# A change to a kernel

A Trainium2 kernel in raw Bass. Each change is traced through the code before it is run; then its result is given, and at the end why.

## The inputs

From the reference program:

~~~python
D_MODEL = 1024
BATCH = 1
SEQ = 1024
DEPTH = 1
N_MEM = 256
MLA_HEADS = 8
MLA_NOPE = 64
MLA_ROPE = 32
MLA_V = 64
MLA_Q_RANK = 256
MLA_KV_RANK = 128
MLA_WIDTH = MLA_HEADS * MLA_V
RET_HEADS = 4
RET_DK = 128
RET_DV = 128
RET_CHUNK = 128
RET_WIDTH = RET_HEADS * RET_DV
X_HEADS = 4
X_HEAD_DIM = D_MODEL // X_HEADS
D_FF = 2816
CONV_W = 3
Q_BLOCK = 128
ROPE_THETA = 10000.0
EPS = 1e-6
IN_WIDTH = MLA_Q_RANK + MLA_KV_RANK + MLA_ROPE + 2 * RET_HEADS * RET_DK + 2 * RET_WIDTH + 2 * D_MODEL
kernel_name = "hybrid_mla_retention_gated_block"
_drawn_inputs = setup_inputs
def setup_inputs(seed: int = 0) -> dict:
    key = jax.random.key(seed)
    ks = jax.random.split(key, 32)
    f32 = jnp.float32
    L = DEPTH
    def w(k, shape, fan_in):
        return jax.random.normal(k, shape, f32) * (fan_in ** -0.5)
    def gain(k, shape):
        return 1.0 + 0.05 * jax.random.normal(k, shape, f32)
    x = jax.random.normal(ks[0], (BATCH, SEQ, D_MODEL), f32)
    mem = jax.random.normal(ks[1], (BATCH, N_MEM, D_MODEL), f32)
    positions = jnp.broadcast_to(jnp.arange(SEQ, dtype=jnp.int32)[None, :], (BATCH, SEQ))
    return {
        "x": x,
        "mem": mem,
        "positions": positions,
        "g_mix": gain(ks[2], (L, D_MODEL)),
        "w_in": w(ks[3], (L, D_MODEL, IN_WIDTH), D_MODEL),
        "b_gate": 0.01 * jax.random.normal(ks[4], (L, 2 * D_MODEL), f32),
        "g_q_lat": gain(ks[5], (L, MLA_Q_RANK)),
        "w_uq": w(ks[6], (L, MLA_Q_RANK, MLA_HEADS * (MLA_NOPE + MLA_ROPE)), MLA_Q_RANK),
        "g_kv_lat": gain(ks[7], (L, MLA_KV_RANK)),
        "w_ukv": w(ks[8], (L, MLA_KV_RANK, MLA_HEADS * (MLA_NOPE + MLA_V)), MLA_KV_RANK),
        "w_proj_mla": w(ks[9], (L, MLA_WIDTH, D_MODEL), MLA_WIDTH),
        "g_ret": gain(ks[10], (L, RET_WIDTH)),
        "w_proj_ret": w(ks[11], (L, RET_WIDTH, D_MODEL), RET_WIDTH),
        "w_out": w(ks[12], (L, D_MODEL, D_MODEL), D_MODEL),
        "g_cross": gain(ks[13], (L, D_MODEL)),
        "g_mem": gain(ks[14], (L, D_MODEL)),
        "w_xq": w(ks[15], (L, D_MODEL, D_MODEL), D_MODEL),
        "w_xkv": w(ks[16], (L, D_MODEL, 2 * D_MODEL), D_MODEL),
        "w_xo": w(ks[17], (L, D_MODEL, D_MODEL), D_MODEL),
        "g_ffn": gain(ks[18], (L, D_MODEL)),
        "w_up": w(ks[19], (L, D_MODEL, 2 * D_FF), D_MODEL),
        "w_conv": w(ks[20], (L, CONV_W, 2 * D_FF), CONV_W),
        "b_conv": 0.01 * jax.random.normal(ks[21], (L, 2 * D_FF), f32),
        "w_down": w(ks[22], (L, D_FF, D_MODEL), D_FF),
        "g_final": gain(ks[23], (D_MODEL,)),
    }
def setup_inputs(seed=0):
    import zlib
    import numpy as np
    out = dict(_drawn_inputs(seed))
    spreads = {}
    factors = {'b_gate': 8.0,
     'g_q_lat': 8.0,
     'g_kv_lat': 8.0,
     'g_ret': 3.153,
     'g_cross': 8.0,
     'g_mem': 6.977,
     'b_conv': 51.949,
     'g_ffn': 8.0}
    for name, (base, spread) in spreads.items():
        noise = np.random.default_rng([zlib.crc32(name.encode()), seed]).standard_normal(out[name].shape)
        drawn = base * np.exp(spread * noise) if base else spread * noise
        out[name] = __import__('jax').numpy.asarray(drawn.astype(out[name].dtype))
    for name, factor in factors.items():
        out[name] = (out[name] * factor).astype(out[name].dtype)
    return out
~~~

## The kernel

This version passes the check below. Parts that the changes do not touch are left out, as marked.

~~~python
import numpy as np
import concourse.bass as bass
from concourse import mybir
from contextlib import ExitStack
D = 1024
T = 1024
P = 128
H2 = 512
KB = D // P
NT = T // P
CH = H2 // P
NMEM = 256
MB = NMEM // P
RH = 4
RDK = 128
MH = 8
NOPE, ROPE, DV = 64, 32, 64
QK = NOPE + ROPE
QR, KVR = 256, 128
# ... lines 20 to 23 left out
FGROUPS = (6, 6, 6, 4)
# ... lines 25 to 36 left out
SLOTS = 4
RAWS = 2
# ... lines 39 to 46 left out
def starts(sizes):
    at, n = {}, 0
    for name, size in sizes:
        at[name] = n
        n += size
    return at, n
SLAB0, FF_SLAB0 = starts((("ret", 4 * RH), ("ga", KB), ("gr", 2 * KB), ("lat", 4), ("mla", 4), ("mix", KB // 2),
                          ("out", KB), ("xq", KB), ("xkv", 2 * KB), ("xo", KB)))
NSLAB = FF_SLAB0 + sum(2 * g + KB for g in FGROUPS)
assert NSLAB % SLOTS == 0 and all(v % SLOTS == 0 for v in SLAB0.values())
USE0, FF_USE0 = starts((("ret", 4 * RH), ("ga", KB), ("gr", 2 * KB), ("lat", 4), ("qrow", NT), ("vrow", NT // 2),
                        ("xt", NT), ("mix", KB), ("out", KB), ("xq", KB), ("xkv", KB), ("xa", 2 * XH), ("xo", KB)))
# ... lines 59 to 66 left out
def build(nc, x, mem, pos, slabs, small, const, out):
# ... lines 68 to 82 left out
    with ctx:
# ... lines 84 to 87 left out
        raw = sb("raw", [P, RAWS, 1024])
        wh = sb("wh", [P, SLOTS, 1024], f32r)
        wl = sb("wl", [P, SLOTS, 1024], f32r)
# ... lines 91 to 101 left out
        ps = ctx.enter_context(nc.psum_tensor("ps", [P, 8, H2], f32))
# ... lines 103 to 133 left out
        g0h, g0l, g1h, g1l = place(32, [("g0h", [P, KB, H2], 1), ("g0l", [P, KB, H2], 1),
                                        ("g1h", [P, KB, H2], 1), ("g1l", [P, KB, H2], 1)])
# ... lines 136 to 140 left out
        mkh, mkl, mvh, mvl = place(32, [("mkh", [P, KB, NMEM], 1), ("mkl", [P, KB, NMEM], 1),
                                        ("mvh", [P, MB, D], 1), ("mvl", [P, MB, D], 1)])
        mth, mtl, vT = place(64, [("mth", [P, KB, NMEM], 1), ("mtl", [P, KB, NMEM], 1),
                                  ("vT", [P, 2, NMEM], 0)])
        pr, xph, xpl = place(64, [("pr", [P, 2, CH, NMEM], 0), ("xph", [P, 2, MB * H2], 1),
                                  ("xpl", [P, 2, MB * H2], 1)])
        (hF,) = place(32, [("hF", [P, KB, T], 0)])
        f0h, f0l = place(64, [("f0h", [P, KB, H2], 1), ("f0l", [P, KB, H2], 1)])
        f1h, f1l = place(0, [("f1h", [P, KB, H2], 1), ("f1l", [P, KB, H2], 1)])
        (hs,) = place(148, [("hs", [P, 2, T], 0)])
        (rbF,) = place(157, [("rbF", [P, 2, H2], 0)])
        fah, fal, z, ya, yb = place(96, [("fah", [P, 6, T], 1), ("fal", [P, 6, T], 1), ("z", [P, T + 2], 0),
                                         ("ya", [P, T], 0), ("yb", [P, T], 0)])
        (yo,) = place(0, [("yo", [P, KB, T], 0)])
        acc2, sq2, ach2, acl2, orows, rs8 = place(64, [
            ("acc2", [P, 2, H2], 0), ("sq2", [P, 2, H2], 0), ("ach2", [P, 2, H2], 1), ("acl2", [P, 2, H2], 1),
            ("orows", [P, 2, D], 0), ("rs8", [P, NT, 2], 0)])
        ident = cn[:, CN0["ident"]:CN0["ident"] + P]
        tri = cn[:, CN0["tri"]:CN0["tri"] + P]
        def col(t, at, i):
            return t[:, at + i:at + i + 1] if isinstance(i, int) else t[:, ds(at + i, 1)]
        def smc(name, i=0):
            return col(sm, SM0[name], i)
        def cnc(name, i=0):
            return col(cn, CN0[name], i)
        def blk(t, i, lo=0, hi=T):
            return t[:, i, lo:hi] if isinstance(i, int) else t[:, ds(i, 1), lo:hi].rearrange("p a n -> p (a n)")
        def half(b):
            return slice(b * H2, (b + 1) * H2)
        s_ga = nc.dram_tensor("s_ga", (KB, P, T), f32, kind="Internal").ap()
        s_mr = nc.dram_tensor("s_mr", (KB, P, T), f32, kind="Internal").ap()
        s_h = nc.dram_tensor("s_h", (KB, P, T), f32, kind="Internal").ap()
# ... lines 173 to 179 stand in the diff
                     "r_hi r_lo y_t gn_st var std yn_done yT_t yg_done y_hi y_lo "
                     "g_st0 g_st1 m_st0 m_st1 "
                     "l_e l_ss l_std l_rc l_c l_hi l_lo k_row k_r1 k_r2 k_T k_hi k_lo "
                     "q_r1 q_rope v_evh o_hi o_lo aux_t aux_hi aux_lo m_s m_mx m_neg m_exp m_ptt m_pth m_ptl "
                     "m_pv m_ri xt_ld0 xt_ld1 xt_ld2 xt_ld3 sa_ld0 sa_ld1 mr_ld0 mr_ld1 mix_m mix_hi mix_lo "
                     "o_gh o_gl o_sq o_ac o_z ac_h ac_l ss_t ss_s rb_r g1_h g1_l h_sp "
                     "xq_h xq_l mm_ld mm_sq mm_st mm_rc mm_n mm_t mm_hi mm_lo kv_h vT_t mv_h mv_l "
                     "xa_s xa_m xa_n xa_e xa_r xa_p xa_t xa_h xa_l xo_h hs_ld0 hs_ld1 "
                     "c_y0 c_y c_s c_g c_hi c_lo c_zp o_y out_st0 out_st1").split():
            S[name] = sem(name)
        d_done, d_free = (S["done0"], S["done1"]), (S["free0"], S["free1"])
        block = ctx.enter_context(nc.Block())
        @block.sync
        def _(sp):
            for t in range(NT):
                sp.dma_start(xs[:, t, :], x[t * P:(t + 1) * P, :]).then_inc(S[f"x_ld{t}"], 16)
                if t == CH - 1:
                    sp.dma_start(cn[:, :], const).then_inc(S["par"], 16)
                    sp.dma_start(sm[:, :], small).then_inc(S["par"], 16)
                    sp.dma_start(posi[:, :], pos).then_inc(S["par"], 16)
                    for j in range(RAWS):
                        sp.dma_start(raw[:, j, :], slabs[j]).then_inc(S[f"ld{j}"], 16)
            for j in range(RAWS, SLOTS):
                sp.wait_ge(S["w_ready"], j - RAWS + 1)
                sp.dma_start(raw[:, j % RAWS, :], slabs[j]).then_inc(S[f"ld{j % RAWS}"], 16)
            with sp.Fori(1, NSLAB // SLOTS) as i:
                for j in range(SLOTS):
                    sp.wait_ge(S["w_ready"], SLOTS * i + (j - RAWS + 1))
# ... lines 208 to 228 stand in the diff
                l = pe.matmul(o, lh, rh, start=start, stop=False)
                if freed:
                    l.then_inc(S["w_used"], freed)
                if extra:
                    extra()
                pe.matmul(o, lh, rl, start=False, stop=False)
                return pe.matmul(o, ll, rh, start=False, stop=stop)
# ... lines 236 to 247 stand in the diff
                    if between[b]:
                        between[b]()
            def dense_late(j, s, u, nk, act, ready):
                pe.wait_ge(S["w_ready"], s + 1)
                for ks in (range(nk - 1), (nk - 1,)):
                    for b in range(2):
                        for k in ks:
                            if k == 0:
                                pe.wait_ge(d_free[b], u)
                            ready(k, b)
                            l = mm3(ps[:, b, :], *wslot(j, k), *act(k, b), k == 0, k == nk - 1, int(b == k == 0))
                        if nk - 1 in ks:
                            l.then_inc(d_done[b], 1)
            def of(h, l):
                return lambda k, b: (h[:, k, half(b)], l[:, k, half(b)])
            pe.wait_ge(S["par"], 48)
            for n in range(2 * KB):
                b, k = n // KB, n % KB
                if k == 0:
                    pe.wait_ge(S["x_row"], CH * (b + 1))
                if n >= 6:
                    pe.wait_ge(S["xT_lo"], n - 5)
                for j in range(CH):
                    l = pe.transpose(ps[:, 2 + n % 6, j * P:(j + 1) * P], xs[:, CH * b + j, k * P:(k + 1) * P], ident)
                l.then_inc(S["xT_t"], 1)
            def rows_qk(h, u):
                w = 2 * h + u
                pe.wait_ge(d_free[u], 4 * h + 2)
                at_least(pe, S["qk_lo"], w)
                for bank, zz in ((2, zq), (3, zk)):
                    for j in range(CH):
# ... lines 279 to 327 left out
            def between(h, last=False):
                first = isinstance(h, int) and h == 0
                old = (lambda f, u: None) if first else (lambda f, u: f(h - 1, u))
# ... lines 331 to 337 left out
            for j, pair in enumerate(between(0)):
                dense(j, j, j, KB, of(uh, ul), between=pair, freed=int(j > 0))
            with pe.Fori(1, RH) as h:
                for j, pair in enumerate(between(h)):
                    dense(j, 4 * h + j, 4 * h + j, KB, of(uh, ul), between=pair)
            for j, pair in enumerate(between(RH, last=True)):
                dense(j, SLAB0["ga"] + j, USE0["ga"] + j, KB, of(uh, ul), between=pair)
            with pe.Fori(1, KB // 4) as i:
                for j in range(4):
                    dense(j, SLAB0["ga"] + 4 * i + j, USE0["ga"] + 4 * i + j, KB, of(uh, ul))
            pe.wait_ge(S["y_lo"], 2 * RH)
            with pe.Fori(0, KB // 2) as i:
                for j in range(4):
                    s, u = SLAB0["gr"] + 4 * i + j, USE0["gr"] + 4 * i + j
                    if j % 2 == 0:
                        dense(j, s, u, KB, of(uh, ul))
                    else:
                        dense(j, s, u, RH, of(yth, ytl))
            for j in range(4):
                dense(j, SLAB0["lat"] + j, USE0["lat"] + j, KB, of(uh, ul), m=(ROPE if j == 3 else P),
                      width=(ROPE if j == 3 else P))
# ... lines 359 to 373 left out
            for j in range(QB):
                pe.wait_ge(S["w_ready"], SLAB0["mla"] + j + 1)
            HW = MH // 2 * QK
            for t in range(NT):
                for b in range(2):
                    pe.wait_ge(d_free[b], USE0["qrow"] + t)
                    for k in range(QB):
                        l = mm3(ps[:, b, 0:HW], cqh[:, k, t * P:(t + 1) * P], cql[:, k, t * P:(t + 1) * P],
                                wh[:, k, b * HW:(b + 1) * HW], wl[:, k, b * HW:(b + 1) * HW], k == 0, k == QB - 1,
                                freed=int(t == b == k == 0))
                    l.then_inc(d_done[b], 1)
# ... lines 385 to 390 left out
            for j in range(2):
                pe.wait_ge(S["w_ready"], SLAB0["mla"] + QB + j + 1)
            for t in range(NT):
                b = t % 2
                pe.wait_ge(d_free[b], USE0["vrow"] + t // 2)
                l = mm3(ps[:, b, :], ckh[:, t * P:(t + 1) * P], ckl[:, t * P:(t + 1) * P], wh[:, 3, 0:MH * DV],
                        wl[:, 3, 0:MH * DV], True, True, freed=(QB if t == 0 else 0))
                l.then_inc(d_done[b], 1)
            def aux(h, n):
# ... lines 400 to 405 left out
                if n < 2:
                    l = mm3(ps[0:NOPE, 0, :], wh[:, 2, h * NOPE:(h + 1) * NOPE], wl[:, 2, h * NOPE:(h + 1) * NOPE],
                            ckh[:, half(b)], ckl[:, half(b)], True, True)
                else:
                    if h == 0 and n == 2:
                        pe.wait_ge(S["q_rope"], NT)
                    for j in range(CH):
                        l = pe.transpose(ps[0:QK, 0, j * P:(j + 1) * P], qrow[:, CH * b + j, h * QK:(h + 1) * QK],
                                         ident)
                        if (h, n, j) == (MH - 1, 2, 0):
                            l.then_inc(S["w_used"], 2)
# ... lines 417 to 484 left out
                    m_scores(w + 2)
                if w and w % CH == 0:
                    m_pv(w // CH - 1)
            m_pv(2 * MH - 1)
            for t in range(NT):
                pe.wait_ge(S[f"xt_ld{t % XR}"], 16 * (t // XR + 1))
                for b in range(2):
                    if t == 0:
                        pe.wait_ge(S["aux_lo"], len(BANK0))
                    else:
                        pe.wait_ge(d_free[b], USE0["xt"] + t)
                    for j in range(CH):
                        k = CH * b + j
                        l = pe.transpose(ps[:, b, j * P:(j + 1) * P], xtile[:, t % XR, k * P:(k + 1) * P], ident)
                    l.then_inc(d_done[b], 1)
            pe.wait_ge(S["o_lo"], 2 * RH)
            for j in range(KB // 2):
                for m in range(2):
                    dense(j, SLAB0["mix"] + j, USE0["mix"] + 2 * j + m, RH, of(oth, otl), width=2 * P, at=m * P,
                          first=(m == 0), freed=int(j > 0))
            dense_late(0, SLAB0["out"], USE0["out"], KB, of(mih, mil),
                       lambda k, b: pe.wait_ge(S["mix_lo"], 2 * k + b + 1))
            for j in range(1, 4):
                dense(j, SLAB0["out"] + j, USE0["out"] + j, KB, of(mih, mil))
            with pe.Fori(1, KB // 4) as i:
                for j in range(4):
                    dense(j, SLAB0["out"] + 4 * i + j, USE0["out"] + 4 * i + j, KB, of(mih, mil))
            def sums(n):
                pe.wait_ge(S["ac_l"], n + 1)
                for b in range(2):
                    pe.matmul(ps[:, 2 + b, :], ones_r[:, :], ach[:, b, :], start=True, stop=False)
                    l = pe.matmul(ps[:, 2 + b, :], ones_r[:, :], acl[:, b, :], start=False, stop=True)
# ... lines 517 to 525 stand in the diff
                for j in range(4):
                    dense(j, SLAB0["xq"] + 4 * i + j, USE0["xq"] + 4 * i + j, KB, halves(g0h, g0l, g1h, g1l))
            pe.wait_ge(S["mm_n"], MB)
            for n in range(KB // 2):
                for k in range(2):
                    for r in range(MB):
                        l = pe.transpose(ps[:, 4 + n, (2 * k + r) * P:(2 * k + r + 1) * P],
                                         mrow[:, r, (2 * n + k) * P:(2 * n + k + 1) * P], ident)
                l.then_inc(S["mm_t"], 1)
            pe.wait_ge(S["mm_lo"], KB)
            def mem_out(i, j, base):
                s = SLAB0["xkv"] + base + 4 * i + j
                b = j % 2
                pe.wait_ge(S["w_ready"], s + 1)
                pe.wait_ge(d_free[b], USE0["xkv"] + base // 2 + 2 * i + j // 2)
                for k in range(KB):
                    l = mm3(ps[:, b, 0:NMEM], *wslot(j, k), mth[:, k, :], mtl[:, k, :], k == 0, k == KB - 1,
                            freed=int(k == 0))
                l.then_inc(d_done[b], 1)
            with pe.Fori(0, 2) as i:
                for j in range(4):
                    mem_out(i, j, 0)
            def value_rows(m, b):
                pe.wait_ge(d_free[b], USE0["xkv"] + (KB + m) // 2 + 1)
                at_least(pe, S["mv_l"], m)
                for r in range(MB):
                    l = pe.transpose(ps[:, 4, r * P:(r + 1) * P], vT[:, b, r * P:(r + 1) * P], ident)
                l.then_inc(S["vT_t"], 1)
            for i in range(2):
                for j in range(4):
                    mem_out(i, j, KB)
                    m = 4 * i + j
                    if m:
                        value_rows(m - 1, (m - 1) % 2)
            def xa_s(v):
                j, b = divmod(v, 2)
                at_least(pe, S["xa_e"], v - 1)
                for t in range(CH):
                    bank = 2 + t // 2 if v % 2 == 0 else 4 + t // 2
                    c = (t % 2) * NMEM
                    q = slice(b * H2 + t * P, b * H2 + (t + 1) * P)
                    for k in range(2):
                        l = mm3(ps[:, bank, c:c + NMEM], xqh[:, 2 * j + k, q], xql[:, 2 * j + k, q],
                                mkh[:, 2 * j + k, :], mkl[:, 2 * j + k, :], k == 0, k == 1)
# ... lines 570 to 576 left out
                l.then_inc(S["xa_t"], 1)
            def xa_pv(v):
                j = v // 2
                pe.wait_ge(S["xa_l"], v + 1)
                if v == 0:
                    pe.wait_ge(S["mv_l"], KB)
                for b in range(2):
                    pe.wait_ge(d_free[b], USE0["xa"] + v)
                    for k in range(MB):
                        c = slice(j * XD + b * P, j * XD + (b + 1) * P)
                        l = mm3(ps[:, b, :], mvh[:, k, c], mvl[:, k, c], xph[:, v % 2, k * H2:(k + 1) * H2],
                                xpl[:, v % 2, k * H2:(k + 1) * H2], k == 0, k == MB - 1)
                    l.then_inc(d_done[b], 1)
            pe.wait_ge(S["xq_l"], 2 * KB)
            for b in range(2):
                pe.wait_ge(d_free[b], USE0["xkv"] + KB)
            xa_s(0)
            value_rows(KB - 1, (KB - 1) % 2)
            pe.wait_ge(S["mv_l"], KB)
            for v in range(2 * XH):
                if v + 1 < 2 * XH:
                    xa_s(v + 1)
                xa_t(v)
                if v:
                    xa_pv(v - 1)
            xa_pv(2 * XH - 1)
            for b in range(2):
                pe.wait_ge(d_free[b], USE0["xo"])
            with pe.Fori(0, KB // 4) as i:
                for j in range(4):
                    dense(j, SLAB0["xo"] + 4 * i + j, USE0["xo"] + 4 * i + j, KB, of(xqh, xql))
            s, u, blocks = FF_SLAB0, FF_USE0, 0
# ... lines 609 to 617 stand in the diff
                with pe.Fori(n0, G // 2) as i:
                    for j in range(4):
                        dense(j, s + 4 * i + j, u + 4 * i + j, KB, halves(f0h, f0l, f1h, f1l))
                s, u, blocks = s + 2 * G, u + 2 * G, blocks + G
                dense_late(0, s, u, G, of(fah, fal),
                           lambda k, b: pe.wait_ge(S["c_lo"], 2 * (blocks - G + k) + b + 1))
                for j in range(1, 4):
                    dense(j, s + j, u + j, G, of(fah, fal))
                with pe.Fori(1, KB // 4) as i:
                    for j in range(4):
                        dense(j, s + 4 * i + j, u + 4 * i + j, G, of(fah, fal))
                s, u = s + KB, u + KB
            pe.wait_ge(S["o_y"], 2 * KB)
            for t in range(NT):
                for b in range(2):
                    pe.wait_ge(d_free[b], FIN_USE0 + t)
                    for j in range(CH):
                        l = pe.transpose(ps[:, b, j * P:(j + 1) * P], yo[:, CH * b + j, t * P:(t + 1) * P], ident)
                    l.then_inc(d_done[b], 1)
                if t == 0:
                    pe.wait_ge(S["ac_l"], 3)
                    for r in range(NT):
                        b, c = r // CH, slice(r % CH * P, (r % CH + 1) * P)
                        pe.matmul(ps[:, 2, 2 * r:2 * r + 2], ach2[:, b, c], ones_r[:, 0:2], start=True, stop=False)
                        l = pe.matmul(ps[:, 2, 2 * r:2 * r + 2], acl2[:, b, c], ones_r[:, 0:2], start=False,
                                      stop=True)
                    l.then_inc(S["ss_t"], 1)
        @block.scalar
        def _(act):
            def copy(o, i, **kw):
                return act.activation(o, i, ACT.Copy, **kw)
            for t in range(NT):
# ... lines 650 to 652 left out
                if t % CH == CH - 1:
                    b = t // CH
                    act.wait_ge(S["x_sq"], t + 1)
                    if b == 0:
                        act.wait_ge(S["par"], 48)
                    act.activation(rst_x[:, CH * b:CH * (b + 1)], ssq[:, CH * b:CH * (b + 1)], ACT.Sqrt,
                                   scale=1.0 / D, bias=cnc("eps")).then_inc(S["x_std"], 1)
            for n in range(2 * KB):
                b, k = n // KB, n % KB
                act.wait_ge(S["xT_t"], n + 1)
                copy(uh[:, k, half(b)], ps[:, 2 + n % 6, :], scale=smc("g_mix", k)).then_inc(S["xT_hi"], 1)
# ... lines 664 to 667 left out
            def evac(h, j, b):
                act.wait_ge(d_done[b], 4 * h + j + 1)
# ... lines 670 to 672 left out
                else:
                    copy((zq, zk, zv)[j][:, half(b)], ps[:, b, :]).then_inc(d_free[b], 1)
            def kr_hi(h, u):
                act.wait_ge(S["rot"], 2 * h + u + 1)
                copy(krh[:, :], rk[:, :]).then_inc(S["kr_hi"], 1)
            def qk_hi(h, u):
                act.wait_ge(S["t_qk"], 2 * h + u + 1)
                copy(qth[:, :], ps[:, 2, :])
                copy(kth[:, :], ps[:, 3, :]).then_inc(S["qk_hi"], 1)
            def v_hi(h, u):
                act.wait_ge(S["rows_v"], 2 * h + u + 1)
                copy(vh[:, :], ps[:, 4, :]).then_inc(S["v_hi"], 1)
            def s_hi(h, u):
                act.wait_ge(S["s_m"], 2 * h + u + 1)
                copy(sh[:, :], t2[:, :]).then_inc(S["s_hi"], 1)
            def r_hi(h, u):
                act.wait_ge(S["r_st"], (CH + 1) * (2 * h + u + 1))
                copy(rsh[:, :], rst[:, 0:CH, :].rearrange("p a n -> p (a n)")).then_inc(S["r_hi"], 1)
# ... lines 691 to 693 left out
            def y_hi(h, u):
                act.wait_ge(S["yg_done"], 2 * h + u + 1)
                apart(act, h)
                copy(blk(yth, h, u * H2, (u + 1) * H2), t1[:, :]).then_inc(S["y_hi"], 1)
# ... lines 698 to 723 left out
            with act.Fori(1, RH) as h:
                order(h, lambda j, b: evac(h, j, b))
            def gate_a(m, b, p):
                act.wait_ge(d_done[b], USE0["ga"] + m + 1)
# ... lines 728 to 741 left out
            def gate_r(i, first):
                for p in range(2):
                    m = 2 * i + p
                    for b in range(2):
                        act.wait_ge(d_done[b], USE0["gr"] + 2 * m + 1)
                        if not first:
# ... lines 748 to 755 left out
            with act.Fori(1, KB // 2) as i:
# ... lines 757 to 759 left out
            for j in range(4):
                for b in range(2):
                    act.wait_ge(d_done[b], USE0["lat"] + j + 1)
                    if j < QB:
                        copy(cqh[:, j, half(b)], ps[:, b, :], scale=smc("g_q_lat", j))
                        act.activation(lz[:, j, half(b)], ps[:, b, :], ACT.Square).then_inc(S["l_e"], 1)
                    elif j == QB:
                        copy(lz[:, j, half(b)], ps[:, b, :])
                        act.activation(lsq[:, half(b)], ps[:, b, :], ACT.Square).then_inc(d_free[b], 1)
                    else:
                        copy(zkr[:, half(b)], ps[0:ROPE, b, :]).then_inc(d_free[b], 1)
# ... lines 771 to 778 left out
            for t in range(NT):
                for b in range(2):
                    act.wait_ge(d_done[b], USE0["qrow"] + t + 1)
                    copy(qrow[:, t, b * HW:(b + 1) * HW], ps[:, b, 0:HW], scale=lrq[:, t, 0:1]).then_inc(
                        d_free[b], 1)
                if t == 1:
                    for b in range(2):
                        act.wait_ge(S["l_c"], b + 1)
                        copy(ckh[:, half(b)], lz[:, QB, half(b)]).then_inc(S["l_hi"], 1)
            R = slice(NOPE, QK)
            for b in range(2):
                act.wait_ge(S["k_T"], b + 1)
                for p in range(2):
                    copy(kbh[R, p, half(b)], ps[R, 6 + b, :]).then_inc(S["k_hi"], 1)
            for t in range(NT):
                act.wait_ge(d_done[t % 2], USE0["vrow"] + t // 2 + 1)
                copy(vrh[:, t, :], ps[:, t % 2, :]).then_inc(S["v_evh"], 1)
            def aux_hi(h, n):
                act.wait_ge(S["aux_t"], USE_OF["aux", h, n] + 1)
                b = n % 2
                if n < 2:
                    copy(kbh[0:NOPE, h % 2, half(b)], ps[0:NOPE, 0, :]).then_inc(S["aux_hi"], 1)
                else:
                    copy(mqh[0:QK, b, :], ps[0:QK, 0, :]).then_inc(S["aux_hi"], 1)
            def m_sum(g):
# ... lines 804 to 806 left out
                copy(oT[r, h // 2, half(b)], ps[r, 0, :]).then_inc(S["aux_hi"], 1)
            def o_hi(fb, b):
                act.wait_ge(S["aux_lo"], USE_OF["sum", 4 * fb + 2 + b] + 1)
                copy(oth[:, fb, half(b)], oT[:, fb, half(b)]).then_inc(S["o_hi"], 1)
# ... lines 811 to 820 left out
            def m_pth(w):
                i, g = UNITS[w][1], w // CH
                at_least(act, S["m_pv"], g - 1)
                for n in range(i // CH + 1):
# ... lines 825 to 827 left out
                    copy((p1h if g % 2 else p0h)[:, c0:c1, i % CH * P:(i % CH + 1) * P],
# ... lines 829 to 852 left out
            for t in range(NT):
                for b in range(2):
                    act.wait_ge(d_done[b], USE0["xt"] + t + 1)
                    copy(hT[:, CH * b:CH * (b + 1), t * P:(t + 1) * P],
# ... lines 857 to 864 left out
            for m in range(KB):
                for b in range(2):
                    act.wait_ge(S["mix_m"], 2 * m + b + 1)
                    copy(mih[:, m, half(b)], sab[:, m % 2, half(b)]).then_inc(S["mix_hi"], 1)
# ... lines 869 to 873 left out
            def square(n, m, b, u, h_, sq_, gh=None, gname=None):
                act.wait_ge(d_free[b], u + m + 1)
                if not isinstance(m, int) or m > 0 or n > 0:
                    act.wait_ge(S["o_ac"], 2 * KB * n + 2 * m + b - 1)
                apart(act, m)
                act.activation(sq_[:, b, :], blk(h_, m, b * H2, (b + 1) * H2), ACT.Square).then_inc(S["o_sq"], 1)
                if gh is not None and b == 0:
                    copy(blk(gh, m, 0, H2), blk(h_, m, 0, H2), scale=smc(gname, m)).then_inc(S["o_gh"], 1)
            def acc_hi(n, acc_, ach_):
                act.wait_ge(S["o_ac"], 2 * KB * (n + 1))
                copy(ach_[:, :, :], acc_[:, :, :]).then_inc(S["ac_h"], 1)
            def rms(n, out_):
                act.wait_ge(S["ss_t"], n + 1)
                act.activation(out_[:, :, :], ps[:, 2:4, :], ACT.Sqrt, scale=1.0 / D,
                               bias=cnc("eps")).then_inc(S["ss_s"], 1)
            def out_block(m):
                for b in range(2):
                    square(0, m, b, USE0["out"], hT, sq, g0h, "g_cross")
                act.dma_start(row(s_h, m), blk(hT, m)).then_inc(S["h_sp"], 16)
            out_block(0)
            with act.Fori(1, KB) as m:
                out_block(m)
            acc_hi(0, acc, ach)
            act.wait_ge(d_done[1], USE0["out"] + KB)
            for m in range(KB):
                copy(g1h[:, m, :], hT[:, m, H2:T], scale=smc("g_cross", m)).then_inc(S["g1_h"], 1)
            rms(0, rbc)
            act.wait_ge(S["h_sp"], 16 * KB)
            act.wait_ge(S["mm_ld"], 16)
            act.wait_ge(S["rb_r"], 1)
            for r in range(MB):
                at_least(act, S["mm_sq"], r)
                act.activation(sq[:, :, :].rearrange("p a n -> p (a n)"), mrow[:, r, :], ACT.Square,
# ... lines 907 to 926 stand in the diff
                     ps[:, 4, 0:NMEM].rearrange("p (r n) -> p r n", r=MB)).then_inc(S["mv_h"], 1)
            for m in range(KB):
                b = m % 2
# ... lines 930 to 935 stand in the diff
                act.wait_ge(S["xa_n"], v + 1)
                at_least(act, S["xa_t"], v - 1)
                for t in range(CH):
                    bank = 2 + t // 2 if v % 2 == 0 else 4 + t // 2
                    c = (t % 2) * NMEM
                    l = act.activation(pr[:, v % 2, t, :], ps[:, bank, c:c + NMEM], ACT.Exp, scale=XD ** -0.5,
                                       bias=aneg[:, v % 2, t:t + 1], accum_out=asum[:, v % 2, t:t + 1])
                l.then_inc(S["xa_e"], 1)
            def xa_hi(v):
                act.wait_ge(S["xa_t"], v + 1)
                copy(xph[:, v % 2, :], ps[:, 6:8, :].rearrange("p a n -> p (a n)")).then_inc(S["xa_h"], 1)
            def xo_hi(v):
                j, u = divmod(v, 2)
                for b in range(2):
                    act.wait_ge(d_done[b], USE0["xa"] + v + 1)
                    copy(xqh[:, 2 * j + b, half(u)], ps[:, b, :]).then_inc(S["xo_h"], 1)
            xa_exp(0)
            v_turned(KB - 1)
            for m in range(2):
                act.dma_start(hs[:, m, :], s_h[m]).then_inc(S[f"hs_ld{m}"], 16)
            for v in range(2 * XH):
                xa_hi(v)
                if v + 1 < 2 * XH:
                    xa_exp(v + 1)
                if v:
                    xo_hi(v - 1)
            xo_hi(2 * XH - 1)
            for m in range(KB):
                for b in range(2):
                    square(1, m, b, USE0["xo"], hF, sq, f0h, "g_ffn")
                if m + 2 < KB:
                    act.dma_start(hs[:, m % 2, :], s_h[m + 2]).then_inc(S[f"hs_ld{m % 2}"], 16)
            acc_hi(1, acc, ach)
            act.wait_ge(d_done[1], USE0["xo"] + KB)
            for m in range(KB):
                copy(f1h[:, m, :], hF[:, m, H2:T], scale=smc("g_ffn", m)).then_inc(S["g1_h"], 1)
            rms(1, rbF)
            def channels(c, i, u):
# ... lines 974 to 989 left out
                for b in range(2):
                    act.wait_ge(S["c_g"], 2 * c + b + 1)
                    apart(act, i)
                    copy(blk(fah, i, b * H2, (b + 1) * H2), yb[:, half(b)]).then_inc(S["c_hi"], 1)
            c0, u = 0, FF_USE0
            for g, G in enumerate(FGROUPS):
                if g == 0:
                    channels(0, 0, FF_USE0)
                with act.Fori(int(g == 0), G) as i:
                    channels(c0 + i, i, u + 2 * i)
                c0, u = c0 + G, u + 2 * G + KB
            with act.Fori(0, KB) as m:
                for b in range(2):
                    square(2, m, b, FIN_USE0 - KB, hF, sq2)
                    copy(blk(yo, m, b * H2, (b + 1) * H2), blk(hF, m, b * H2, (b + 1) * H2),
# ... lines 1005 to 1010 left out
            for t in range(NT):
                act.wait_ge(d_done[0], FIN_USE0 + t + 1)
                if t >= 2:
                    act.wait_ge(S[f"out_st{t % 2}"], 16 * (t // 2))
                copy(orows[:, t % 2, 0:H2], ps[:, 0, :], scale=rs8[:, t, 0:1]).then_inc(d_free[0], 1)
# ... lines 1016 to 1021 left out
        def _(dve):
            def lo(o, full, h_):
                return dve.tensor_tensor(o, full, h_.bitcast(f32), ALU.subtract)
            def stt(o, a, s_, b_, op0, op1):
                return dve.scalar_tensor_tensor(out=o, in0=a, scalar=s_, in1=b_, op0=op0, op1=op1)
            dve.wait_ge(S["par"], 48)
# ... lines 1028 to 1038 left out
            for n in range(2 * KB):
                b, k = n // KB, n % KB
                dve.wait_ge(S["xT_hi"], n + 1)
                stt(ul[:, k, half(b)], ps[:, 2 + n % 6, :], smc("g_mix", k), uh[:, k, half(b)].bitcast(f32), ALU.mult,
                    ALU.subtract).then_inc(S["xT_lo"], 1)
# ... lines 1044 to 1064 left out
            def rotate(h, u):
# ... lines 1066 to 1073 left out
                for n, (bank, dst, f, ta, tb) in enumerate(((2, rq, "xi", t1, t2), (3, rk, "zeta", t3, t4))):
# ... lines 1075 to 1084 left out
                    dve.tensor_tensor(o[:, :, 0, :], a_[:, 0], b_[:, 0], ALU.subtract)
# ... lines 1086 to 1121 left out
            def norm_y(h, u):
# ... lines 1123 to 1135 left out
                for j in range(CH):
                    l = dve.tensor_scalar(yn[:, j * P:(j + 1) * P], ps[:, 6, j * P:(j + 1) * P], mvv[:, j, 0:1],
                                          rsd[:, 1, j:j + 1], ALU.subtract, ALU.mult)
                l.then_inc(S["yn_done"], 1)
            def gate_y(h, u):
# ... lines 1141 to 1147 left out
                lo(blk(ytl, h, u * H2, (u + 1) * H2), t1[:, :], blk(yth, h, u * H2, (u + 1) * H2)).then_inc(
# ... lines 1149 to 1173 left out
            with dve.Fori(1, RH) as h:
                order(h)
            order(RH, last=True)
            def mul_r(i, first):
                for p in range(2):
                    m = 2 * i + p
                    for b in range(2):
                        dve.wait_ge(d_done[b], USE0["gr"] + 2 * m + 2)
                        dve.wait_ge(d_free[b], USE0["gr"] + 2 * m + 1)
                        if not first:
# ... lines 1184 to 1187 left out
            with dve.Fori(1, KB // 2) as i:
# ... lines 1189 to 1192 left out
            for n in range(2 * QB):
                j, b = divmod(n, 2)
                dve.wait_ge(S["l_e"], n + 1)
                stt(cql[:, j, half(b)], ps[:, b, :], smc("g_q_lat", j), cqh[:, j, half(b)].bitcast(f32), ALU.mult,
                    ALU.subtract).then_inc(d_free[b], 1)
# ... lines 1198 to 1214 left out
            dve.tensor_tensor(krow[:, :, NOPE:NOPE + R16], k1[:, :, 0, :], k2[:, :, 0, :], ALU.subtract).then_inc(
# ... lines 1216 to 1218 left out
            for t in range(NT):
# ... lines 1220 to 1231 left out
                dve.tensor_tensor(x1, qr1[:, :, 0:R16], qr2[:, :, 0:R16], ALU.subtract)
# ... lines 1233 to 1266 left out
            def m_ptl(w):
                i, g = UNITS[w][1], w // CH
                for n in range(i // CH + 1):
                    q = PIECE0[w] + n
                    c0, c1 = CH * n, min(CH * (n + 1), i + 1)
                    at = (slice(None), slice(c0, c1), slice(i % CH * P, (i % CH + 1) * P))
                    dve.wait_ge(S["m_pth"], q + 1)
                    lo((p1l if g % 2 else p0l)[at],
                       ps[:, 6 + q % 2, 0:(c1 - c0) * P].rearrange("p (a n) -> p a n", n=P),
                       (p1h if g % 2 else p0h)[at]).then_inc(S["m_ptl"], 1)
# ... lines 1277 to 1311 left out
            for m in range(KB):
                dve.wait_ge(S[f"sa_ld{m % 2}"], 16 * (m // 2 + 1))
                dve.wait_ge(S[f"mr_ld{m % 2}"], 16 * (m // 2 + 1))
                for b in range(2):
                    a_ = sab[:, m % 2, half(b)]
                    dve.wait_ge(d_done[b], USE0["mix"] + m + 1)
# ... lines 1318 to 1322 left out
            def resid(n, m, u, h_, res, acc_, sq_, gh=None, gl=None, gname=None):
                for b in range(2):
                    dve.wait_ge(d_done[b], u)
                    hb = blk(h_, m, b * H2, (b + 1) * H2)
                    dve.tensor_tensor(hb, ps[:, b, :], res(b), ALU.add).then_inc(d_free[b], 1)
                    q = 2 * KB * n + 2 * m + b
                    if gh is not None and b == 0:
                        dve.wait_ge(S["o_gh"], KB * n + m + 1)
                        stt(blk(gl, m, 0, H2), hb, smc(gname, m), blk(gh, m, 0, H2).bitcast(f32), ALU.mult,
                            ALU.subtract).then_inc(S["o_gl"], 1)
# ... lines 1333 to 1341 left out
            def g1_lo(n, h_, gh, gl, gname):
                for m in range(KB):
                    dve.wait_ge(S["g1_h"], KB * n + m + 1)
                    stt(gl[:, m, :], h_[:, m, H2:T], smc(gname, m), gh[:, m, :].bitcast(f32), ALU.mult,
                        ALU.subtract).then_inc(S["g1_l"], 1)
            def h0_block(m):
                resid(0, m, USE0["out"] + m + 1, hT, lambda b: blk(hT, m, b * H2, (b + 1) * H2), acc, sq, g0h, g0l,
# ... lines 1349 to 1351 left out
            with dve.Fori(1, KB) as m:
                h0_block(m)
            acc_lo(0, acc, ach, acl)
            g1_lo(0, hT, g1h, g1l, "g_cross")
# ... lines 1356 to 1364 left out
            with dve.Fori(0, KB) as m:
                for b in range(2):
                    dve.wait_ge(d_done[b], USE0["xq"] + m + 1)
# ... lines 1368 to 1370 left out
                    lo(blk(xql, m, b * H2, (b + 1) * H2), xf[:, b, :], blk(xqh, m, b * H2, (b + 1) * H2)).then_inc(
                        S["xq_l"], 1)
            for k in range(KB):
                dve.wait_ge(S["mm_hi"], 2 * (k // 2) + 2)
                c = (k % 2) * NMEM
                stt(mtl[:, k, :], ps[:, 4 + k // 2, c:c + NMEM], smc("g_mem", k), mth[:, k, :].bitcast(f32), ALU.mult,
                    ALU.subtract).then_inc(S["mm_lo"], 1)
            with dve.Fori(0, KB // 2) as i:
                for b in range(2):
                    dve.wait_ge(S["kv_h"], 2 * i + b + 1)
                    lo(blk(mkl, 2 * i + b, 0, NMEM), ps[:, b, 0:NMEM], blk(mkh, 2 * i + b, 0, NMEM)).then_inc(
                        d_free[b], 1)
            def v_turned(m):
                dve.wait_ge(S["mv_h"], m + 1)
                lo(mvl[:, :, m * P:(m + 1) * P], ps[:, 4, 0:NMEM].rearrange("p (r n) -> p r n", r=MB),
# ... lines 1386 to 1430 left out
            for m in range(KB):
                dve.wait_ge(S[f"hs_ld{m % 2}"], 16 * (m // 2 + 1))
                resid(1, m, USE0["xo"] + m + 1, hF, lambda b: hs[:, m % 2, half(b)], acc, sq, f0h, f0l, "g_ffn")
            acc_lo(1, acc, ach, acl)
            g1_lo(1, hF, f1h, f1l, "g_ffn")
# ... lines 1436 to 1440 left out
            def channels(c, i, u):
                def conv(x_, b):
                    q = 4 * c + 2 * x_ + b
                    y = (yb if x_ else ya)[:, half(b)]
                    dve.wait_ge(d_done[b], u + x_ + 1)
# ... lines 1446 to 1464 left out
                for b in range(2):
                    y = yb[:, half(b)]
                    dve.wait_ge(S["c_hi"], 2 * c + b + 1)
                    lo(blk(fal, i, b * H2, (b + 1) * H2), y, blk(fah, i, b * H2, (b + 1) * H2)).then_inc(S["c_lo"], 1)
            c0, u = 0, FF_USE0
            for g, G in enumerate(FGROUPS):
                if g == 0:
                    channels(0, 0, u)
                with dve.Fori(int(g == 0), G) as i:
                    channels(c0 + i, i, u + 2 * i)
                c0, u = c0 + G, u + 2 * G
                if g < len(FGROUPS) - 1:
                    with dve.Fori(0, KB) as m:
                        for b in range(2):
                            hb = blk(hF, m, b * H2, (b + 1) * H2)
                            dve.wait_ge(d_done[b], u + m + 1)
                            dve.tensor_tensor(hb, ps[:, b, :], hb, ALU.add).then_inc(d_free[b], 1)
                else:
                    dve.wait_ge(d_done[0], u + 1)
                    clear(2, acc2)
                    with dve.Fori(0, KB) as m:
                        resid(2, m, u + m + 1, hF, lambda b: blk(hF, m, b * H2, (b + 1) * H2), acc2, sq2)
# ... lines 1487 to 1491 left out
            for t in range(NT):
                dve.wait_ge(d_done[1], FIN_USE0 + t + 1)
# ... lines 1494 to 1497 left out
def weight_slabs(w_in, w_uq, w_ukv, w_proj_mla, w_proj_ret, w_out, w_xq, w_xkv, w_xo, w_up, w_down):
    out = np.zeros((NSLAB, P, 1024), np.float32)
# ... lines 1500 to 1505 left out
    def cols(w, m, width=P):
        return w[:, m * width:(m + 1) * width]
# ... lines 1508 to 1519 left out
    kv = w_ukv.reshape(KVR, MH, NOPE + DV)
    put(kv[:, :, :NOPE].reshape(KVR, -1))
    put(kv[:, :, NOPE:].reshape(KVR, -1))
# ... lines 1523 to 1535 left out
    assert n == NSLAB
# ... lines 1537 to 1571 left out
~~~

## The check

Each version is built for the chip and then run in the instruction-level simulator with its race detector on. The run must end, and the outputs must be finite and agree with the reference within bounds. A version can fail by a data race, a semaphore race, a deadlock, NaN or inf, wrong values, a read of memory that it has not written, or a refusal by the build. The simulator fills memory that was never written with NaN and refuses most reads of bytes that still belong to an earlier tile.

## Change 1, to the kernel above

~~~diff
--- before.py
+++ after.py
@@ -173,7 +173,7 @@
         def row(t, i):
             return t[i] if isinstance(i, int) else t[ds(i, 1)].rearrange("a p n -> (a p) n")
         S = {}
-        for name in ("ld0 ld1 w_hi w_ready w_used par done0 done1 free0 free1 "
+        for name in ("ld0 ld1 w_hi w_kv_hi w_ready w_used par done0 done1 free0 free1 "
                      "x_ld0 x_ld1 x_ld2 x_ld3 x_ld4 x_ld5 x_ld6 x_ld7 x_sq x_std x_rs x_row xT_t xT_hi xT_lo "
                      "cst angs sinr sins "
                      "rows_qk rot_t rot t_qk qk_hi qk_lo kr_hi kr_lo rows_v v_hi v_lo s_t s_m s_hi s_lo kv_t r_st gn_rc "
@@ -208,21 +208,28 @@
                     sp.dma_start(raw[:, j % RAWS, :], row(slabs, SLOTS * i + j)).then_inc(S[f"ld{j % RAWS}"], 16)
         @block.gpsimd
         def _(pool):
-            def split(i, j):
+            def split(i, j, made=0, both=True):
                 s = SLOTS * i + j
+                if not both:
+                    pool.wait_ge(S["w_kv_hi"], s - SLAB0["xkv"] + 1)
+                    pool.tensor_tensor(wl[:, j, :], raw[:, j % RAWS, :], wh[:, j, :].bitcast(f32),
+                                       ALU.subtract).then_inc(S["w_ready"], 1)
+                    return
                 pool.wait_ge(S[f"ld{j % RAWS}"], 16 * (SLOTS // RAWS * i + j // RAWS + 1))
                 if not isinstance(i, int) or i > 0:
                     pool.wait_ge(S["w_used"], SLOTS * (i - 1) + j + 1)
                 apart(pool, i)
                 pool.tensor_scalar(wh[:, j, :], raw[:, j % RAWS, :], 1.0, None, ALU.mult).then_inc(S["w_hi"], 1)
-                pool.wait_ge(S["w_hi"], s + 1)
+                pool.wait_ge(S["w_hi"], s - made + 1)
                 pool.tensor_tensor(wl[:, j, :], raw[:, j % RAWS, :], wh[:, j, :].bitcast(f32),
                                    ALU.subtract).then_inc(S["w_ready"], 1)
             for j in range(SLOTS):
                 split(0, j)
-            with pool.Fori(1, NSLAB // SLOTS) as i:
-                for j in range(SLOTS):
-                    split(i, j)
+            kv, xo = SLAB0["xkv"] // SLOTS, SLAB0["xo"] // SLOTS
+            for a, b, made, both in ((1, kv, 0, True), (kv, xo, 0, False), (xo, NSLAB // SLOTS, 2 * KB, True)):
+                with pool.Fori(a, b) as i:
+                    for j in range(SLOTS):
+                        split(i, j, made, both)
         @block.tensor
         def _(pe):
             def mm3(o, lh, ll, rh, rl, start, stop, freed=0, extra=None):
@@ -236,12 +243,15 @@
             def wslot(j, k, n=P, at=0, width=None):
                 c = k * (width or n) + at
                 return wh[:, j, c:c + n], wl[:, j, c:c + n]
-            def dense(j, s, u, nk, act, width=P, at=0, m=P, freed=1, first=True, between=(None, None)):
+            def dense(j, s, u, nk, act, width=P, at=0, m=P, freed=1, first=True, between=(None, None),
+                      ready=None):
                 if first:
                     pe.wait_ge(S["w_ready"], s + 1)
                 for b in range(2):
                     at_least(pe, d_free[b], u)
                     for k in range(nk):
+                        if ready:
+                            ready(k, b)
                         l = mm3(ps[0:m, b, :], *wslot(j, k, m, at, width), *act(k, b), k == 0, k == nk - 1,
                                 freed if first and b == k == 0 else 0)
                     l.then_inc(d_done[b], 1)
@@ -517,9 +527,8 @@
                 l.then_inc(S["ss_t"], 1)
             def halves(h0, l0, h1, l1):
                 return lambda k, b: (h0[:, k, :], l0[:, k, :]) if b == 0 else (h1[:, k, :], l1[:, k, :])
-            pe.wait_ge(S["o_gl"], KB)
-            dense(0, SLAB0["xq"], USE0["xq"], KB, halves(g0h, g0l, g1h, g1l),
-                  between=(lambda: (sums(0), pe.wait_ge(S["g1_l"], KB)), None))
+            dense(0, SLAB0["xq"], USE0["xq"], KB, halves(g0h, g0l, g1h, g1l), between=(lambda: sums(0), None),
+                  ready=lambda k, b: pe.wait_ge(S["g1_l"] if b else S["o_gl"], k + 1))
             for j in range(1, 4):
                 dense(j, SLAB0["xq"] + j, USE0["xq"] + j, KB, halves(g0h, g0l, g1h, g1l))
             with pe.Fori(1, KB // 4) as i:
@@ -609,9 +618,8 @@
             for g, G in enumerate(FGROUPS):
                 n0 = 0
                 if g == 0:
-                    pe.wait_ge(S["o_gl"], 2 * KB)
-                    dense(0, s, u, KB, halves(f0h, f0l, f1h, f1l),
-                          between=(lambda: (sums(1), pe.wait_ge(S["g1_l"], 2 * KB)), None))
+                    dense(0, s, u, KB, halves(f0h, f0l, f1h, f1l), between=(lambda: sums(1), None),
+                          ready=lambda k, b: pe.wait_ge(S["g1_l"] if b else S["o_gl"], KB + k + 1))
                     for j in range(1, 4):
                         dense(j, s + j, u + j, KB, halves(f0h, f0l, f1h, f1l))
                     n0 = 1
@@ -907,20 +915,34 @@
                                accum_out=mst[:, 0, r:r + 1]).then_inc(S["mm_sq"], 1)
             act.wait_ge(S["mm_sq"], MB)
             act.activation(mst[:, 1, :], mst[:, 0, :], ACT.Sqrt, scale=1.0 / D, bias=cnc("eps")).then_inc(S["mm_st"], 1)
-            with act.Fori(0, KB) as m:
+            def slab_hi(n, j):
+                s = SLAB0["xkv"] + n + j
+                act.wait_ge(S[f"ld{j % RAWS}"], 16 // RAWS * (s - j % RAWS) + 16)
+                act.wait_ge(S["w_used"], s - SLOTS + 1)
+                copy(wh[:, j % SLOTS, :], raw[:, j % RAWS, :]).then_inc(S["w_kv_hi"], 1)
+            def xq_block(m):
                 for b in range(2):
                     act.wait_ge(d_free[b], USE0["xq"] + m + 1)
                     apart(act, m)
                     copy(blk(xqh, m, b * H2, (b + 1) * H2), xf[:, b, :]).then_inc(S["xq_h"], 1)
+            with act.Fori(0, KB - SLOTS) as m:
+                xq_block(m)
+            for j in range(SLOTS):
+                xq_block(KB - SLOTS + j)
+                if j < SLOTS - 1:
+                    slab_hi(0, j)
             for k in range(KB):
                 act.wait_ge(S["mm_t"], k // 2 + 1)
                 c = (k % 2) * NMEM
                 copy(mth[:, k, :], ps[:, 4 + k // 2, c:c + NMEM], scale=smc("g_mem", k)).then_inc(S["mm_hi"], 1)
-            with act.Fori(0, KB // 2) as i:
-                for b in range(2):
-                    act.wait_ge(d_done[b], USE0["xkv"] + i + 1)
+            slab_hi(0, SLOTS - 1)
+            with act.Fori(0, KB // SLOTS) as i:
+                for j in range(SLOTS):
+                    b = j % 2
+                    act.wait_ge(d_done[b], USE0["xkv"] + 2 * i + j // 2 + 1)
                     apart(act, i)
-                    copy(blk(mkh, 2 * i + b, 0, NMEM), ps[:, b, 0:NMEM]).then_inc(S["kv_h"], 1)
+                    copy(blk(mkh, SLOTS * i + j, 0, NMEM), ps[:, b, 0:NMEM]).then_inc(S["kv_h"], 1)
+                    slab_hi(SLOTS * (i + 1), j)
             def v_turned(m):
                 act.wait_ge(S["vT_t"], m + 1)
                 copy(mvh[:, :, m * P:(m + 1) * P],
@@ -930,6 +952,8 @@
                 act.wait_ge(d_done[b], USE0["xkv"] + KB // 2 + m // 2 + 1)
                 at_least(act, S["vT_t"], m - 1)
                 copy(vT[:, b, :], ps[:, b, 0:NMEM]).then_inc(d_free[b], 1)
+                if m < SLOTS:
+                    slab_hi(KB + SLOTS, m)
                 if m:
                     v_turned(m - 1)
             def xa_exp(v):
~~~

### Trace

1. Hunks in order.
 - Semaphore list: adds `w_kv_hi`.
 - Pool: `split` gains `made` and `both`. With `both=False` it skips the `ld`/`w_used` waits and the `wh` write. The loop is cut into three ranges.
 - `dense`: gains `ready`, called before each `mm3`.
 - First `xq` block: whole waits on `o_gl`, `g1_l` become per-k waits.
 - First FFN block: the same, offset KB.
 - ACT: `slab_hi` writes `wh` from `raw` for the xkv slabs. It is placed among `xq_block`, the `mth` copies and the `mkh` loop, which now runs 2 trips of 4.
 - ACT value loop: `slab_hi(KB + SLOTS, m)` for m<4.

2. Numbers. `SLAB0`: ret 0, ga 16, gr 24, lat 40, mla 44, mix 48, out 52, xq 60, xkv 68, xo 84; FF 92; NSLAB = 92+44+32 = 168. So `kv` = 17, `xo` = 21, end 42. Pool ranges are 1..16, 17..20 and 21..41, covering every slab from 4 to 167 once. ACT calls give n=0 (68–71), n=4 (72–75), n=8 (76–79), n=12 (80–83): 16 slabs in order, matching `2 * KB` for `made`.

3. Do the counts agree? Pool at s=68 waits `w_kv_hi` >= 1, at s=83 >= 16; ACT makes exactly 16. At s=84 pool waits `w_hi` >= 84-16+1 = 69: pool made 68 for slabs 0–67, plus this one. At s=167 it waits 152 = 168-16. Right.

4. Is `16 // RAWS * (s - j % RAWS) + 16` the same load count? s=68: 8*68+16 = 560; old form 16*(2*17+0+1) = 560. s=71: 8*70+16 = 576; old 16*(34+1+1) = 576. s=83: 672; old 16*(40+1+1) = 672. Equal. ACT's `w_used` wait `s - SLOTS + 1` equals `SLOTS*(i-1)+j+1`.

5. Are the bytes ordered? ACT writes `wh[j]` after `w_used` >= s-3. PE increments `w_used` on the first matmul of the following slab, and the Trainium skill on TensorE says matmuls complete in program order, so slab s-4 is finished. Pool's old write of that slot precedes PE's use through `w_ready`, so the cross-engine WAW is ordered too. Pool's `wl[j]` write has lost its own `w_used` and `ld` waits, but `w_kv_hi` is incremented by an ACT copy that waited for both. PE sees `wh` through ACT → `w_kv_hi` → pool → `w_ready`. SP refills `raw[j%2]` at `w_ready` >= s+1, which follows pool's read and, through `w_kv_hi`, ACT's read. Both `ld` semaphores get their next DMA only after ACT's wait was met. Nothing is left open among these five accesses.

6. `apart(pool, i)` is skipped and `slab_hi` has none; its body is left out. Does anything rest on it? The remaining pool instruction is the printed wait-then-`tensor_tensor` with static slots, and the chain of step 5 orders its bytes by semaphores alone. The same chain covers `slab_hi`, whose operands are static too.

7. Can ACT's in-order waits close a cycle? First trips, by hand.
 - `xq_block(4)` done; `slab_hi(0,0)`, s=68: `w_used` >= 65 needs PE to begin slab 65 (xq m=5). That needs `d_free` for m=4, already seen by ACT, and slab 65 from pool, which precedes any `w_kv_hi` wait. SP loads 68 after `w_ready` >= 67 (slab 66, needing `w_used` >= 63). Met.
 - s=69: `w_used` >= 66, xq m=6, after block 5 was freed. Met.
 - s=70: load needs `w_ready` >= 69, slab 68 split by pool after `w_kv_hi` 1; `w_used` >= 67 is xq m=7. Met.
 - s=71: `w_used` >= 68 is the first matmul of `mem_out(0,0,0)`, behind `pe.wait_ge(S["mm_lo"], KB)`. All eight `mm_hi` increments stand before this call in ACT's stream, so DVE can finish `mm_lo`; slab 68 is ready. Had this call stood with the other three, it would have hung; it does not.

8. `mkh` loop, i=0. j=0: `d_done[0]` >= base+1, copy, then s=72 wants slab 69 begun: `d_free[1]` >= base is the xq evacuation. j=1: s=73 wants slab 70 begun: bank 0 >= base+1, DVE's `lo` after `kv_h` 1, already given. j=3: s=75 wants slab 72: bank 0 >= base+2 from `kv_h` 3, and `w_ready` >= 73 from `w_kv_hi` 5. Last, i=1 j=3: s=79 wants slab 76, `mem_out(0,0,KB)`: bank 0 >= base+4 from `kv_h` 7. All met. Index `SLOTS*i+j` runs 0..7 and increments `kv_h` in the order DVE's `2*i+b+1` expects; `d_done` values base+2i+j//2+1 reproduce the old ones.

9. Value loop, where PE also waits on ACT's `v_turned`. m=0: s=80 wants slab 77; bank 1 >= base+4, met. m=1: s=81 wants slab 78, behind `value_rows(0,0)`: `d_free[0]` >= base+5, made by the m=0 copy. m=2: s=82 wants slab 79, behind `value_rows(1,1)` with `mv_l` >= 1; that needs `v_turned(0)`, which ACT issued at m=1. m=3: s=83 wants slab 80, behind `value_rows(2,0)` with `mv_l` >= 2 from `v_turned(1)`, issued at m=2; slab 80 was split after `w_kv_hi` 13. No cycle. Pool then meets slab 84: `w_used` >= 81, and PE proceeds on its own.

10. Per-k waits. b=0 reads `g0h/g0l` block k after `o_gl` >= k+1. DVE increments that after waiting `o_gh` for the same block, so the ACT half is covered. Also `at_least(pe, d_free[b], u)` comes first, so block 7's evacuation of bank 0 precedes any matmul. b=1 reads `g1` block k after `g1_l` >= k+1, incremented behind `g1_h` for that m. `sums(0)` still runs between the halves on banks 2–3, before any `g1_l` wait, as before. In the FFN, offsets KB+k+1 match `KB * n + m + 1` with n=1. The waits interrupt bank 0's or 1's group, but no other group opens there.

11. Operand legality. An ACT `Copy` from fp32 SBUF to f32r SBUF is the form of `copy(krh[:, :], rk[:, :])`. Any rounding difference from pool's multiply is returned by `wl = raw - wh`. `Copy` sits in every activation table set, by the Trainium skill on ScalarE. The printed names number 152, now 153.

12. Weighing: no fault found. The riskiest new access is ACT's `wh` write in the midst of its own stream, closed by `act.wait_ge(S["w_used"], s - SLOTS + 1)` and by placing `slab_hi(0, SLOTS - 1)` after the `mth` copies. The left-out DVE lines around xq and `apart` remain a small doubt. The forecast is a pass.

Verdict before the run: it passes the check (chance of passing: 89 in 100).

### Result

The version passed the check.

## Why change 1 passed

A near version failed with a semaphore race:

~~~text
SemaphoreRace: Activation (I-9411) increments semaphore 102:w_hi from 68 to 69 and is not ordered after Pool (I-188)'s wait for it >= 68, which can be met by Pool (I-184) (incremented it to 68) and also by this update: on hardware the wait may pass after either.
~~~

From that version to this one:

~~~diff
--- before.py
+++ after.py
@@ -174,5 +174,5 @@
             return t[i] if isinstance(i, int) else t[ds(i, 1)].rearrange("a p n -> (a p) n")
         S = {}
-        for name in ("ld0 ld1 w_hi w_ready w_used par done0 done1 free0 free1 "
+        for name in ("ld0 ld1 w_hi w_kv_hi w_ready w_used par done0 done1 free0 free1 "
                      "x_ld0 x_ld1 x_ld2 x_ld3 x_ld4 x_ld5 x_ld6 x_ld7 x_sq x_std x_rs x_row xT_t xT_hi xT_lo "
                      "cst angs sinr sins "
@@ -209,8 +209,8 @@
         @block.gpsimd
         def _(pool):
-            def split(i, j, both=True):
+            def split(i, j, made=0, both=True):
                 s = SLOTS * i + j
                 if not both:
-                    pool.wait_ge(S["w_hi"], s + 1)
+                    pool.wait_ge(S["w_kv_hi"], s - SLAB0["xkv"] + 1)
                     pool.tensor_tensor(wl[:, j, :], raw[:, j % RAWS, :], wh[:, j, :].bitcast(f32),
                                        ALU.subtract).then_inc(S["w_ready"], 1)
@@ -221,5 +221,5 @@
                 apart(pool, i)
                 pool.tensor_scalar(wh[:, j, :], raw[:, j % RAWS, :], 1.0, None, ALU.mult).then_inc(S["w_hi"], 1)
-                pool.wait_ge(S["w_hi"], s + 1)
+                pool.wait_ge(S["w_hi"], s - made + 1)
                 pool.tensor_tensor(wl[:, j, :], raw[:, j % RAWS, :], wh[:, j, :].bitcast(f32),
                                    ALU.subtract).then_inc(S["w_ready"], 1)
@@ -227,8 +227,8 @@
                 split(0, j)
             kv, xo = SLAB0["xkv"] // SLOTS, SLAB0["xo"] // SLOTS
-            for a, b, both in ((1, kv, True), (kv, xo, False), (xo, NSLAB // SLOTS, True)):
+            for a, b, made, both in ((1, kv, 0, True), (kv, xo, 0, False), (xo, NSLAB // SLOTS, 2 * KB, True)):
                 with pool.Fori(a, b) as i:
                     for j in range(SLOTS):
-                        split(i, j, both)
+                        split(i, j, made, both)
         @block.tensor
         def _(pe):
@@ -920,5 +920,5 @@
                 act.wait_ge(S[f"ld{j % RAWS}"], 16 // RAWS * (s - j % RAWS) + 16)
                 act.wait_ge(S["w_used"], s - SLOTS + 1)
-                copy(wh[:, j % SLOTS, :], raw[:, j % RAWS, :]).then_inc(S["w_hi"], 1)
+                copy(wh[:, j % SLOTS, :], raw[:, j % RAWS, :]).then_inc(S["w_kv_hi"], 1)
             def xq_block(m):
                 for b in range(2):
~~~

The place most likely to break is the count that tells Pool a `wh` slab is written. For the xkv slabs ACT now makes `wh`, while Pool may still be splitting the slab before.

In the near version both engines incremented `w_hi`. Pool's wait for >= 68 is, by the count, likely that of slab 67 (`s + 1`), with I-184 its own `wh` write. I-9411 is likely `slab_hi(0, 0)`, slab 68. That copy waits only for `w_used` >= 65 and for its load, which SP issues after `w_ready` >= 67, that is, after slab 66. Neither waits for slab 67's split. So ACT's increment could stand in for Pool's, and Pool could subtract a `wh` slot not yet written. The message states the fault: the wait can be met by the increment meant for it and also by a later one that is not ordered after the wait.

Here ACT ends with `.then_inc(S["w_kv_hi"], 1)`, and Pool waits on `S["w_kv_hi"], s - SLAB0["xkv"] + 1`. In the printed code `w_hi` is now incremented by Pool alone and `w_kv_hi` by ACT alone. `made` = 16 keeps the later `w_hi` counts right: slab 84 waits for 69, and Pool made 68 for slabs 0 to 67. A wrong offset there (not run) would hang or pass early.

On a chip. No chip run of this version is shown, and a pass in the simulator leaves that open.

The trace in hindsight. The forecast was right. Steps 3, 5 and 7 to 9 carry it: the counts, the byte order and the absence of a wait cycle. The recount gives 16 ACT slabs (68 to 83), load counts 560, 576 and 672, and 152 names before `w_kv_hi`.

The gap: step 3 checks that the `w_kv_hi` and `w_hi` counts agree but does not ask whether a second engine's increment could meet Pool's waits, the fault that the near version shows. Step 12 names the `wh` write as riskiest and closes it by `w_used`, which leaves that question aside.

Step 6 argues around `apart`, whose body is left out. Step 11 leans on `krh`, whose dtype is not printed. The result settles both doubts, and the one about the unseen DVE lines, for the simulator only.

To carry over. When part of a producer's work moves to another engine, check that each counting semaphore still has increments from one engine only, or that each increment by either engine is ordered after the waits for the counts before it or after the increments that those waits count, as `d_free`, which ACT and DVE both increment, needs. When the count is split in two, recount every offset on both sides.
